# A change to a kernel

A Trainium2 kernel in raw Bass. Each change is traced through the code before it is run; then its result is given, and at the end why.

## The inputs

From the reference program:

~~~python
D_MODEL = 1024
BATCH = 1
SEQ = 256
DEPTH = 2
SSD_EXPAND = 2
SSD_INNER = SSD_EXPAND * D_MODEL
SSD_HEAD_DIM = 64
SSD_HEADS = SSD_INNER // SSD_HEAD_DIM
SSD_GROUPS = 4
SSD_STATE = 128
SSD_CONV = 5
SSD_CHUNK = 128
SSD_CONV_CH = SSD_INNER + 2 * SSD_GROUPS * SSD_STATE
DIFF_HEAD_DIM = 64
DIFF_HEADS = D_MODEL // (2 * DIFF_HEAD_DIM)
DIFF_WIDTH = DIFF_HEADS * 2 * DIFF_HEAD_DIM
Q_BLOCK = 128
ROPE_THETA = 10000.0
MEM_TOKENS = 256
CROSS_HEADS = 4
CROSS_HEAD_DIM = D_MODEL // CROSS_HEADS
CROSS_WIDTH = CROSS_HEADS * CROSS_HEAD_DIM
N_BRANCH = 3
IN_COLS = (SSD_INNER + SSD_CONV_CH + 2 * SSD_HEADS + 4 * DIFF_WIDTH
           + 2 * CROSS_WIDTH + N_BRANCH * D_MODEL)
DEEPNORM_ALPHA = (2 * DEPTH) ** 0.25
DEEPNORM_BETA = (8 * DEPTH) ** -0.25
NORM_EPS = 1e-5
N_META = 16
CONV_GROUPS = 8
CONV_GROUP_DIM = 64
D_CONV = CONV_GROUPS * CONV_GROUP_DIM
CONV_WIDTH = 3
MLA_HEADS = 8
QK_NOPE = 64
QK_ROPE = 32
V_HEAD = 64
Q_LORA = 256
KV_LORA = 128
NEG_INF = -1e30
def setup_inputs(seed=0):
    out = dict(first_inputs(seed))
    for name, value in second_inputs(seed + 1).items():
        if name != "x":
            out[name + "_2"] = value
    return out
def setup_inputs(seed=0):
    import zlib
    import numpy as np
    out = dict(_drawn_inputs(seed))
    spreads = {}
    factors = {'mem': 6.403,
     'conv_b': 8.0,
     'd_skip': 8.0,
     'ssd_norm_w': 8.0,
     'diff_lam': 8.0,
     'diff_norm_w': 8.0,
     'w_mem_kv': 6.037,
     'w_br_cross': 6.103,
     'gate_b': 8.0,
     'ln_g': 3.697,
     'ln_b': 3.611,
     'mix_b_gate_2': 8.0,
     'q_norm_g_2': 8.0,
     'kv_norm_g_2': 8.0}
    for name, (base, spread) in spreads.items():
        noise = np.random.default_rng([zlib.crc32(name.encode()), seed]).standard_normal(out[name].shape)
        drawn = base * np.exp(spread * noise) if base else spread * noise
        out[name] = __import__('jax').numpy.asarray(drawn.astype(out[name].dtype))
    for name, factor in factors.items():
        out[name] = (out[name] * factor).astype(out[name].dtype)
    return out
~~~

## The kernel

This version passes the check below. Parts that the changes do not touch are left out, as marked.

~~~python
import math
from contextlib import ExitStack
import concourse.bass as bass
from concourse import mybir
import numpy as np
F32 = mybir.dt.float32
F32R = mybir.dt.float32r
I32 = mybir.dt.int32
ACT = mybir.ActivationFunctionType
ALU = mybir.AluOpType
AXX = mybir.AxisListType.X
ds = bass.ds
P = 128
D = 1024
KT = D // P
DEPTH = 2
SEQ = 256
META = 16
TOK2 = META + SEQ
TOK_TILES = [(0, 128), (128, 128), (256, 16)]
SSD_INNER, SSD_HEADS, GROUPS, HEADS_PER_GROUP = 2048, 32, 4, 8
# ... lines 22 to 30 left out
CONV_TAPS, CONV_TILES = 5, 24
DIFF_DIM, CROSS_DIM = 64, 256
ALPHA = (2 * DEPTH) ** 0.25
# ... lines 34 to 37 left out
D_FF = 2816
FT = D_FF // P
# ... lines 40 to 45 left out
PB_CONVB, PB_NORM, PB_GATE, PB_LNG, PB_LNB, PB_DNW = 0, 24, 40, 64, 72, 80
PB_ROWS = 81
PA_ROWS = CONV_TAPS * CONV_TILES
PC_LNG, PC_LNB, PC_GATE, PC_CONV, PC_QN, PC_KVN = 0, 24, 48, 64, 76, 78
PC_ROWS = 79
K_ID = 0
K_MU = K_ID + P
K_ML = K_MU + 2 * P
K_ONES = K_ML + 2 * P
# ... lines 55 to 59 left out
K_CAUS = K_SIN2 + TOK2
K_CAUS2 = K_CAUS + 3 * P
# ... lines 62 to 64 left out
K_COLS = K_SUB + P
# ... lines 66 to 70 left out
SETUP_H = 15
L1_Q, L1_H = 42, 80
A_Q, B_Q, C_Q, D_Q = 0, 16, 32, 40
A_H, B_H, C_H, D_H = 0, 32, 64, 76
# ... lines 75 to 78 left out
M1_H, M3_H, M4_H, M5_H, F2_H = 26, 34, 54, 62, 66
# ... lines 80 to 121 left out
def build(nc, a):
    ctx = ExitStack()
    with ctx:
        def sb(name, shape, dt=F32):
            return ctx.enter_context(nc.sbuf_tensor(name, shape, dt))
        def sem(name):
            return ctx.enter_context(nc.semaphore(name))
# ... lines 129 to 134 left out
        const = sb("const", [P, K_COLS])
        xT = sb("xT", [P, KT, TOK2])
        x_hi = sb("x_hi", [P, KT, TOK2], F32R)
# ... lines 138 to 142 left out
        scratch, scratch_r = overlaid("scratch", [P, SCRATCH])
# ... lines 144 to 149 left out
        skip_all = sb("skip_all", [P, DEPTH, SSD_HEADS])
        skip = sb("skip", [P, DEPTH, 16])
        cosT = sb("cosT", [P, SEQ])
        sinT = sb("sinT", [P, SEQ])
        lam = sb("lam", [P, DEPTH, 8])
        dt_tok = sb("dt_tok", [P, 2, 64])
# ... lines 156 to 161 stand in the diff
            return buf[:, at:at + n * w].rearrange("p (n w) -> p n w", w=w)
        ident = const[:, K_ID:K_ID + P]
        ones = const[:, K_ONES:K_ONES + P]
        mu, ml = const[:, K_MU:K_MU + 2 * P], const[:, K_ML:K_ML + 2 * P]
        y_ssd = view(big, 0, 16, SEQ)
        y_diff = view(big, 4096, 8, SEQ)
# ... lines 168 to 195 left out
        conv_in = cut(6, SEQ + 4)
        expo = view(scratch, 0, 2, 768)
        xbc = cut(6, SEQ)
# ... lines 199 to 202 left out
        cum_row = cut(2, SEQ)
        decay = cut(2, 768)
        y_tmp = cut(1, SEQ)[:, 0, :]
        y_sq = cut(2, SEQ)
# ... lines 207 to 239 left out
        hi_ready = sem("weights_hi_ready")
        lo_ready = sem("weights_lo_ready")
        gd = sem("tile_done")
# ... lines 243 to 255 stand in the diff
        S = {n: sem(n) for n in names.split()}
        block = ctx.enter_context(nc.Block())
        def rows(w):
# ... lines 259 to 265 left out
        def _(sp):
            sp.dma_start(const[:, :], a["constants"]).then_inc(tabs_in, 16)
# ... lines 268 to 270 left out
            def unit(Q, u, l, *pieces):
                moves = [(raw[:, u % RAW, k0:k0 + nk, c0:c0 + n], wcols(name, l, wk, nk, c, n)) for k0, nk, c0, n, name, wk, c in pieces]
                sp.wait_ge(lo_ready, 4 * Q + 2 * u + (LO_CREDIT - 2))
                for dst, src in moves:
                    sp.dma_start(dst, src).then_inc(wr[u % RAW], 16)
# ... lines 276 to 280 left out
            with sp.Fori(0, DEPTH) as l:
                L = l * L1_Q
# ... lines 283 to 311 left out
            with sp.Fori(0, DEPTH) as l:
                L = l * L2_Q + BASE2_Q
# ... lines 314 to 331 left out
                feed_forward(l, L + F2_Q, "ffn2_w_up_2", "ffn2_w_down_2")
            for t in range(2):
                for b in range(2):
# ... lines 335 to 340 stand in the diff
            def bank(T, k):
                pe.wait_ge(gf[k % 2], T + k // 2 + 1)
            def tile(T, k, out, pairs):
                bank(T, k)
                n = len(pairs)
                for j, (w, x) in enumerate(pairs):
                    m = mm(out, w, x, start=(j == 0), stop=(j == n - 1))
                return m.then_inc(gd, 1)
            def read(T, k):
                pe.wait_ge(gf[k % 2], T + k // 2 + 2)
            def split(Q, p):
                pe.wait_ge(lo_ready, 4 * Q + p + 1 + LO_CREDIT)
# ... lines 353 to 357 left out
            def proj(Q, T, k, p, x, n=SEQ, j0=0, nk=KT, ready=None):
                bank(T, k)
                split(Q, p)
                for j in range(j0, j0 + nk):
                    if ready is not None:
                        pe.wait_ge(S["x_ready"], ready + j + 1)
                    m = passes(ps[k % 2][:, 0:n], p % PARTS, j, x, j, j == j0, j == j0 + nk - 1)
                return m.then_inc(gd, 1)
            x1 = (x_hi[:, :, META:TOK2], x_lo[:, :, META:TOK2])
# ... lines 367 to 410 left out
            tri_le, tri_ge = mu[:, 0:P], ml[:, P:2 * P]
            with pe.Fori(0, DEPTH) as l:
                L, LH = l * L1_Q, l * L1_H + SETUP_H
                pe.wait_ge(S["x_full"], l + 1)
                for t in range(2):
                    for j in range(KT):
                        m = mm(ps[2 + t][:, 0:64], xT[:, j, META + t * P:META + (t + 1) * P],
# ... lines 418 to 433 stand in the diff
                        for j in range(4):
                            m = pe.transpose(ps[2 + t][:, j * P:(j + 1) * P], xbc[:, j, t * P:(t + 1) * P], ident)
                        m.then_inc(S["xs_turned"], 1)
                    pe.wait_ge(S["conv_ready"], G * 6 + 6)
# ... lines 438 to 453 stand in the diff
                        if j >= 2:
                            pe.wait_ge(S["expo_ready"], G * 8 + j - 1)
                        sel = const[0:8, K_ID + j:K_ID + j + 1].to_broadcast([8, P])
                        for d in range(2):
                            m = mm(ps[2 + j % 2][:, d * SEQ:(d + 1) * SEQ], sel, cum_row[0:8, d, :], start=True, stop=True)
                        m.then_inc(S["bc_done"], 1)
                    def head(j):
                        p = j // 2
                        if j % 2 == 0 and p >= 2:
                            pe.wait_ge(S["y_gated"], G * 4 + p - 1)
                        pe.wait_ge(S["w_ready"], G * 8 + j + 1)
# ... lines 465 to 469 left out
                        mm(out[:, 0:P], x[0], w[:, 384:512], start=False, stop=False, skip_group_check=True)
                        mm(out, x[1], w[:, 512:768], start=False, stop=True, skip_group_check=True).then_inc(S["y_done"], 1)
# ... lines 472 to 486 stand in the diff
                        bank(T, k)
                        split(Q, p + 1)
# ... lines 489 to 613 left out
            with pe.Fori(0, DEPTH) as l:
                L, LH, NL = l * L2_Q + BASE2_Q, l * L2_H + BASE2_H, l * 3 + DEPTH
# ... lines 616 to 700 left out
        def _(act):
            def fn(out, in_, f, **kw):
                return act.activation(out, in_, f, **kw)
            def copy(out, in_, scale=1.0):
                return act.activation(out, in_, ACT.Copy, scale=scale)
            def done(T, k):
                act.wait_ge(gd, T * 2 + k + 1)
            def split(Q, p):
                if p % 2 == 0:
                    act.wait_ge(wr[p // 2 % RAW], (Q + p // PARTS + 1) * UNIT_INC)
                copy(w_hi[:, p % PARTS, :, :], raw[:, p // 2 % RAW, :, (p % 2) * P:(p % 2 + 1) * P]).then_inc(hi_ready, 1)
# ... lines 712 to 724 stand in the diff
                    fn(squares[:, o, 0:n], xT[:, o, c], ACT.Square).then_inc(S["sq_ready"], 1)
                act.wait_ge(S["off_done"], NL + 1)
                fn(off2[:, 0:n], ps[4][:, 0:n], ACT.Square).then_inc(S["off_squared"], 1)
                act.wait_ge(S["var_ready"], NL + 1)
# ... lines 729 to 735 stand in the diff
            def spread(src, n):
                return src.unsqueeze(0).to_broadcast([P, n])
            load(pos_i, spread(a["positions"][0], SEQ))
            for l in range(DEPTH):
                load(rows_a[0:PA_ROWS, l, :], a["conv_w"][l].rearrange("k (t p) -> (k t) p", p=P))
                for at, src in ((PB_CONVB, a["conv_b"][l]), (PB_NORM, a["ssd_norm_w"][l]), (PB_LNG, a["ln_g"][l]),
# ... lines 742 to 786 left out
            fn(cosT[:, :], red[:, 1, :], ACT.Sin).then_inc(S["rope_ready"], 1)
            with act.Fori(0, DEPTH) as l:
                L, LH = l * L1_Q, l * L1_H + SETUP_H
                for p in range(PARTS):
                    split(L + A_Q, p)
                act.wait_ge(S["dt_pre"], l + 1)
                fn(dt_x[:, 2, :], dt_x[:, 1, :], ACT.Exp).then_inc(S["dt_exp"], 1)
                with act.Fori(0, GROUPS) as g:
                    Q, T, G = L + g * 4 + A_Q, LH + g * 8 + A_H, l * GROUPS + g
                    def conv_tanh(j):
                        act.wait_ge(S["conv_acc"], G * 6 + j + 1)
                        if j >= 2:
                            act.wait_ge(S["conv_ready"], G * 6 + j - 1)
                        fn(xbc_t[:, j % 2, :], xbc[:, j, :], ACT.Tanh).then_inc(S["conv_tanh"], 1)
# ... lines 801 to 806 stand in the diff
                    conv_tanh(5)
                    def z_tanh(j):
# ... lines 809 to 823 stand in the diff
                        act.wait_ge(S["bc_done"], G * 8 + j + 1)
                        for d, t, to, of in cuts:
                            m = fn(expo[:, j % 2, to], ps[2 + j % 2][:, of], ACT.Relu, scale=-1.0, bias=cum_group[:, t, d, j:j + 1])
                        m.then_inc(S["expo_ready"], 1)
                        act.drain()
                        if j >= 2:
                            act.wait_ge(S["y_done"], G * 8 + j - 1)
                        fn(decay[:, j % 2, :], expo[:, j % 2, :], ACT.Exp, scale=-1.0).then_inc(S["decay_ready"], 1)
                    def gate(j):
                        done(T, 10 + j)
                        fn(gate1[:, ds(g * 6 + j, 1), :].rearrange("p a s -> p (a s)"), ps[j % 2][:, 0:SEQ], ACT.Tanh, scale=0.5,
                           bias=pb_[:, ds(l * PB_ROWS + g * 6 + (PB_GATE + j), 1)]).then_inc(gf[j % 2], 1)
# ... lines 836 to 857 stand in the diff
                with act.Fori(0, 4) as i:
                    Q, T, N = L + i * 4 + B_Q, LH + i * 8 + B_H, l * 4 + i
                    def evac(k, out, scale=1.0):
                        done(T, k)
                        copy(out, ps[k % 2][:, 0:SEQ], scale).then_inc(gf[k % 2], 1)
# ... lines 863 to 871 left out
                    def exps(h):
                        for c in range(2):
                            b = 2 * h + c
                            act.wait_ge(S["s_max"], N * 4 + b + 1)
                            for t in range(2):
                                m = fn(prob[b][:, t, :], ps[2 + b][:, t * SEQ:(t + 1) * SEQ], ACT.Exp,
                                       bias=stats[:, 2 * b + t:2 * b + t + 1], accum_out=stats[:, 8 + 2 * b + t:9 + 2 * b + t])
# ... lines 879 to 906 left out
                    fn(o_sq, ps[2][:, :], ACT.Square).then_inc(S["o_squared"], 1)
                    done(T, 15)
                    fn(cg_t[:, 1, :], ps[1][:, 0:SEQ], ACT.Tanh, scale=0.5).then_inc(S["cg_tanh"], 1)
                    split(Q, 19)
                    act.wait_ge(S["cturned"], N + 1)
                    copy(pcT.rearrange("p a b -> p (a b)"), ps[5][:, :]).then_inc(S["cT_ready"], 1)
                    act.wait_ge(S["o_var"], N + 1)
                    fn(o_rs, o_rs2, ACT.Sqrt).then_inc(S["o_rsq"], 1)
                act.wait_ge(S["ssd_ready"], l + 1)
                for c in range(8):
# ... lines 917 to 919 left out
                    copy(y_hi[:, 4 * c:4 * c + 4, :], y_all[:, 4 * c:4 * c + 4, :]).then_inc(S["y_hi_ready"], 1)
                with act.Fori(0, 4) as i:
                    Q, T = L + i * 2 + C_Q, LH + i * 3 + C_H
                    for p, k in ((4, 0), (5, 1), (6, 0), (7, 1), (8, 2), (9, 3), (10, 4), (11, 5)):
                        split_after(Q, T, k, p)
                    act.wait_ge(S["merged_sum"], l * 4 + i + 1)
# ... lines 926 to 933 stand in the diff
                        done(T + i * 2, j)
                        fn(ff_t[:, j, :], ps[j][:, 0:TOK2], ACT.Tanh, scale=0.5).then_inc(S["ff_tanh"], 1)
                        split(Q + i, j + 4)
                    for j in range(2):
                        split_after(Q + i, T + i * 2, 2 + j, j + 6)
                        act.wait_ge(gf[j], T + i * 2 + 3)
# ... lines 940 to 946 stand in the diff
                    else:
# ... lines 948 to 955 stand in the diff
                    split(L, p)
                feed_forward(l * 2, L, LH, NL, row + PC_LNB, PARTS)
                Q, T = L + M1_Q, LH + M1_H
                def evac(T, k, out, scale=1.0, m=P):
                    done(T, k)
                    copy(out, ps[k % 2][0:m, 0:TOK2], scale).then_inc(gf[k % 2], 1)
# ... lines 962 to 965 left out
                fn(lat_sq, lat_raw, ACT.Square).then_inc(S["lat_squared"], 1)
# ... lines 967 to 972 left out
                fn(lat_rs[:, 0:2, :], lat_rs[:, 0:2, :], ACT.Sqrt).then_inc(S["lrs_ready"], 1)
# ... lines 974 to 980 left out
                with act.Fori(0, 4) as i:
                    Q, T, N = L + i + M3_Q, LH + i * 5 + M3_H, l * 4 + i
                    def gate(j):
                        done(T, 6 + j)
                        fn(gate2[:, ds(i * 4 + j, 1), :].rearrange("p a s -> p (a s)"), ps[j % 2][:, 0:TOK2], ACT.Tanh, scale=0.5,
                           bias=pc_[:, ds(row + i * 4 + (PC_GATE + j), 1)]).then_inc(gf[j % 2], 1)
                        split(Q, j + 4)
# ... lines 988 to 1013 left out
                    copy(y2_hi[:, ds(i + 4, 1), :].rearrange("p a s -> p (a s)"), ps[2][:, 0:TOK2]).then_inc(S["mla_hi"], 1)
                with act.Fori(0, 2) as i:
                    Q, T = L + i + M4_Q, LH + i * 4 + M4_H
                    for j in range(2):
                        for p in (2 * j, 2 * j + 1):
                            split_after(Q, T, 2 * p + 1, p + 4)
                        act.wait_ge(S["merged_sum"], l * 4 + i * 2 + (4 * DEPTH + j + 1))
                        copy(x_hi[:, ds(i * 4 + 2 * j, 2), :], m_sum2).then_inc(S["merged_hi"], 1)
# ... lines 1022 to 1029 stand in the diff
                done(T, k)
                copy(out_tok[:, k // 2, (k % 2) * 512:(k % 2) * 512 + 512], ps[k % 2][:, :]).then_inc(gf[k % 2], 1)
        @block.vector
        def _(v):
            tt, ts, stt = v.tensor_tensor, v.tensor_scalar, v.scalar_tensor_tensor
            taps, pb_, pc_ = [t[:, :, :].rearrange("p l n -> p (l n)") for t in (pa_all, pb_all, pc_all)]
            def done(T, k):
                v.wait_ge(gd, T * 2 + k + 1)
            def read(T, k):
                v.wait_ge(gf[k % 2], T + k // 2 + 2)
# ... lines 1040 to 1045 left out
            def x_rest(h):
                t = slice(4 * h, 4 * h + 4)
                tt(x_lo[:, t, :], xT[:, t, :], xh_f[:, t, :], ALU.subtract).then_inc(S["x_ready"], 4)
            def split(Q, p):
                v.wait_ge(hi_ready, 4 * Q + p + 1)
                tt(w_lo[:, p % PARTS, :, :], raw[:, p // 2 % RAW, :, (p % 2) * P:(p % 2 + 1) * P], wh_f[:, p % PARTS, :, :],
                   ALU.subtract).then_inc(lo_ready, 1)
            for s in (gf[0], gf[1], S["att_ready"], S["cross_ready"], S["mla_ready"]):
                v.sem_inc(s, 1)
            v.sem_inc(lo_ready, LO_CREDIT)
            for h in range(2):
# ... lines 1057 to 1063 stand in the diff
            v.wait_ge(params_in, 16 * PARAM_LOADS)
            v.wait_ge(tabs_in, 16)
            li = lam_in.rearrange("p l (a b c) -> p (l a) b c", a=2, b=2)
            tt(lam_tmp.rearrange("p l (a c) -> p (l a) c", a=4)[:, 0:2 * DEPTH, :], li[:, :, 0, :], li[:, :, 1, :], ALU.mult)
            v.drain()
            v.tensor_reduce(stats[:, 0:2 * DEPTH], lam_tmp.rearrange("p l (a c) -> p (l a) c", a=4)[:, 0:2 * DEPTH, :], AXX,
                            ALU.add).then_inc(S["lam_dot"], 1)
# ... lines 1071 to 1091 left out
            for c in (C1, C2, C3):
                v.drain()
                stt(an, red[:, 3, :], -c, an, ALU.mult, ALU.add)
            v.drain()
            ts(red[:, 0, :], an, PI_DOWN, -PI_DOWN, ALU.min, ALU.max)
            ts(red[:, 2, :], an, math.pi / 2, -TWO_PI, ALU.is_gt, ALU.mult)
            v.drain()
# ... lines 1099 to 1105 stand in the diff
                    stt(xT[:, o, c], xT[:, o, c], scale, p, ALU.mult, ALU.add).then_inc(gf[o % 2], 1)
                else:
                    tt(xT[:, o, c], xT[:, o, c], p, ALU.add).then_inc(gf[o % 2], 1)
            def centre(NL, scale, n):
                c = slice(TOK2 - n, TOK2)
                v.wait_ge(S["mean_done"], NL + 1)
                for h in range(2):
                    t = xT[:, 3 * h:3 * h + 3, c]
                    tt(t, t, wide(ps[2][:, 0:n], 3), ALU.subtract).then_inc(S["centred"], 1)
# ... lines 1115 to 1117 left out
            def layer_norm(NL, g_col, b_col, params, n):
                c = slice(TOK2 - n, TOK2)
                def less_offset(h):
                    t = xT[:, 4 * h:4 * h + 4, c]
                    tt(t, t, wide(ps[4][:, 0:n], 4), ALU.subtract)
                v.wait_ge(S["off_squared"], NL + 1)
                less_offset(0)
                v.wait_ge(S["var_done"], NL + 1)
                tt(rstd[:, 0:n], ps[3][:, 0:n], off2[:, 0:n], ALU.subtract).then_inc(S["var_ready"], 1)
                less_offset(1)
                v.wait_ge(S["rstd_ready"], NL + 1)
                v.reciprocal(rstd[:, 0:n], rstd_in[:, 0:n])
                v.drain()
                def lower(o):
                    v.wait_ge(S["x_hi_ready"], NL * KT + KT + o + 1)
                    stt(x_lo[:, o, c], xT[:, o, c], params[:, ds(b_col + o, 1)], xh_f[:, o, c], ALU.add,
                        ALU.subtract).then_inc(S["x_ready"], 1)
                for o in range(KT):
                    stt(xT[:, o, c], xT[:, o, c], params[:, ds(g_col + o, 1)], rstd[:, 0:n], ALU.mult,
                        ALU.mult).then_inc(S["ln_scaled"], 1)
                    if o >= 2:
# ... lines 1139 to 1151 stand in the diff
                nega_l = flat(neg_a[:, ds(l, 1), :])
                for t in range(2):
                    v.wait_ge(S["dt_done"], l * 2 + t + 1)
                    tt(dt_x[:, 0, t * 64:(t + 1) * 64], ps[2 + t][:, 0:64], bias_l, ALU.add)
                v.drain()
                stt(dt_x[:, 1, :], dt_x[:, 0, :], -1.0, dt_x[:, 0, :], ALU.mult, ALU.min).then_inc(S["dt_pre"], 1)
                v.wait_ge(S["dt_exp"], l + 1)
# ... lines 1159 to 1179 left out
                with v.Fori(0, GROUPS) as g:
                    Q, T, G = L + g * 4 + A_Q, LH + g * 8 + A_H, l * GROUPS + g
                    v.drain()
                    for d in range(2):
                        m = v.tensor_copy(a_group[:, :, d, :], a_tok[:, :, ds(g * 8 + d * 32, 8)])
                    m.then_inc(S["a_staged"], 1)
                    v.memset(conv_in[:, :, 0:2], 0.0)
                    v.memset(conv_in[:, :, 2 + SEQ:4 + SEQ], 0.0)
# ... lines 1188 to 1199 stand in the diff
                        v.wait_ge(S["conv_tanh"], G * 6 + j + 1)
                        stt(xbc[:, j, :], xbc_t[:, j % 2, :], 1.0, xbc[:, j, :], ALU.add, ALU.mult).then_inc(S["conv_ready"], 1)
                    def z_silu_tile(j):
                        v.wait_ge(S["z_tanh"], G * 4 + j + 1)
                        stt(z_silu[:, j, :], z_t[:, j % 2, :], 1.0, ps[j % 2][:, 0:SEQ], ALU.add, ALU.mult).then_inc(gf[j % 2], 1)
                    for j in range(6):
                        conv(j)
                        split(Q, j + 4)
                        if j:
# ... lines 1209 to 1215 stand in the diff
                    tt(cb[:, 0:256], ps[6][:, 0:256], mu, ALU.mult)
                    tt(cb[:, 256:384], ps[6][:, 384:512], mu[:, 0:P], ALU.mult)
                    tt(cb[:, 384:512], ps[6][:, 0:128], ml[:, P:2 * P], ALU.mult)
                    tt(cb[:, 512:768], ps[6][:, 256:512], ml, ALU.mult)
# ... lines 1220 to 1222 left out
                    def weigh(j):
                        v.wait_ge(S["decay_ready"], G * 8 + j + 1)
# ... lines 1225 to 1228 left out
                    def gate_y(p):
                        v.drain()
                        v.wait_ge(S["y_done"], G * 8 + 2 * p + 2)
                        stt(y_tmp, xbc[:, p, :], skip.rearrange("p l t -> p (l t)")[:, ds(l * 16 + g * 4 + p, 1)],
                            ps[4 + 2 * (p % 2)][:, 0:SEQ], ALU.mult, ALU.add)
                        v.drain()
                        stt(flat(y_ssd[:, ds(g * 4 + p, 1), :]), y_tmp, 0.5, z_silu[:, p, :], ALU.mult,
# ... lines 1236 to 1248 stand in the diff
                with v.Fori(0, 4) as i:
                    v.wait_ge(S["ssd_rs"], l + 1)
                    for j in range(4):
                        y = flat(y_ssd[:, ds(i * 4 + j, 1), :])
                        stt(y, y, pb_[:, ds(l * PB_ROWS + i * 4 + (PB_NORM + j), 1)], rs_ssd[:, 0, :], ALU.mult, ALU.mult)
                v.drain()
                v.sem_inc(S["ssd_ready"], 1)
                with v.Fori(0, 4) as i:
# ... lines 1257 to 1259 left out
                    for n in range(4):
# ... lines 1261 to 1265 left out
                        tt(qk[:, n, :], rope_t[:, 0, :], rope_t[:, 1, :], ALU.add).then_inc(S["qk_ready"], 1)
# ... lines 1267 to 1322 left out
                for c in range(8):
                    v.wait_ge(S["y_hi_ready"], l * 8 + c + 1)
                    t = slice(4 * c, 4 * c + 4)
                    tt(y_lo[:, t, :], y_all[:, t, :], y_hi[:, t, :].bitcast(F32), ALU.subtract).then_inc(S["y_split"], 1)
                with v.Fori(0, 4) as i:
                    Q, T = L + i * 2 + C_Q, LH + i * 3 + C_H
                    v.drain()
                    for b in range(3):
                        for o in range(2):
                            done(T, 2 * b + o)
                            stt(part[:, 2 * b + o, :], flat(gate1[:, ds(i * 2 + b * KT + o, 1), :]), 1.0, ps[o][:, 0:SEQ],
                                ALU.add, ALU.mult).then_inc(gf[o], 1)
# ... lines 1335 to 1337 left out
                    tt(part[:, 0:2, :], part[:, 0:2, :], part[:, 2:4, :], ALU.add)
                    v.drain()
                    tt(m_sum, part[:, 0:2, :], part[:, 4:6, :], ALU.add).then_inc(S["merged_sum"], 1)
                    v.drain()
                    v.wait_ge(S["merged_hi"], l * 4 + i + 1)
                    tt(x_lo[:, ds(i * 2, 2), META:TOK2], m_sum, xh_f[:, ds(i * 2, 2), META:TOK2], ALU.subtract).then_inc(S["merged_ready"], 1)
# ... lines 1344 to 1350 stand in the diff
            def feed_forward(f, Q, T, NL, g_col, b_col, ahead):
                with v.Fori(0, FT // 2) as i:
                    for j in range(2):
                        v.drain()
                        v.wait_ge(S["ff_tanh"], f * FT + i * 2 + j + 1)
                        stt(ff_g[:, j, :], ff_t[:, j, :], 1.0, ps[j][:, 0:TOK2], ALU.add, ALU.mult).then_inc(gf[j], 1)
                        split(Q + i, j + 4)
                    v.drain()
                    for j in range(2):
# ... lines 1360 to 1362 left out
                        v.wait_ge(S["h_hi_ready"], f * FT + i * 2 + j + 1)
                        tt(flat(h_lo[:, ds(i * 2 + j, 1), :]), ff_h[:, j, :], flat(hh_f[:, ds(i * 2 + j, 1), :]),
                           ALU.subtract).then_inc(S["h_ready"], 1)
                for n in range(4):
                    for r in range(6):
# ... lines 1368 to 1374 stand in the diff
            with v.Fori(0, DEPTH) as l:
                L, LH, NL, row = l * L2_Q + BASE2_Q, l * L2_H + BASE2_H, l * 3 + DEPTH, l * PC_ROWS
                for p in range(PARTS):
                    split(L, p)
                feed_forward(l * 2, L, LH, NL, row + PC_LNG, row + PC_LNB, PARTS)
# ... lines 1380 to 1409 left out
                for n in range(3):
                    v.drain()
                    for k in range(4):
                        tap = pc_[:, ds(row + (PC_CONV + 4 * n + k), 1)]
# ... lines 1414 to 1422 left out
                with v.Fori(0, 4) as i:
# ... lines 1424 to 1455 left out
                    tt(flat(y2_lo[:, ds(i + 4, 1), :]), ps[2][:, 0:TOK2], flat(mla_f[:, ds(i, 1), :]), ALU.subtract).then_inc(S["mla_ready"], 1)
                with v.Fori(0, 2) as i:
                    Q, T = L + i + M4_Q, LH + i * 4 + M4_H
                    for j in range(2):
                        v.drain()
                        for o in range(2):
                            for b in range(2):
                                done(T, 4 * j + 2 * o + b)
                                stt(part2[:, 2 * b + o, :], flat(gate2[:, ds(i * 4 + (b * KT + 2 * j + o), 1), :]), 1.0,
                                    ps[b][:, 0:TOK2], ALU.add, ALU.mult).then_inc(gf[b], 1)
                            split(Q, 2 * j + o + 4)
                        v.drain()
                        tt(m_sum2, part2[:, 0:2, :], part2[:, 2:4, :], ALU.add).then_inc(S["merged_sum"], 1)
                        v.drain()
                        v.wait_ge(S["merged_hi"], l * 4 + i * 2 + (4 * DEPTH + j + 1))
                        t = ds(i * 4 + 2 * j, 2)
                        tt(x_lo[:, t, :], m_sum2, xh_f[:, t, :], ALU.subtract).then_inc(S["merged_ready"], 1)
# ... lines 1473 to 1479 stand in the diff
_INS = ["x", "mem", "positions", "w_in", "conv_w", "conv_b", "dt_bias", "a_log", "d_skip", "ssd_norm_w", "diff_lam",
        "diff_norm_w", "w_mem_kv", "w_br_ssd", "w_br_diff", "w_br_cross", "gate_b", "w_out", "ln_g", "ln_b",
# ... lines 1482 to 1499 left out
~~~

## The check

Each version is built for the chip and then run in the instruction-level simulator with its race detector on. The run must end, and the outputs must be finite and agree with the reference within bounds. A version can fail by a data race, a semaphore race, a deadlock, NaN or inf, wrong values, a read of memory that it has not written, or a refusal by the build. The simulator fills memory that was never written with NaN and refuses most reads of bytes that still belong to an earlier tile. The race detector takes semaphore waits and drains, with what follows from them, as order. Queue order serves between TensorE's matmuls and transposes, except in the row-tile case below; on another engine it does not order a compute instruction's write after an earlier compute instruction's read, whatever the distance. It also counts as data races, when nothing orders them, two engines on one PSUM bank and 32-partition quadrant, reads included; two matmuls from different row tiles of one tiling mode into one bank and quadrant; and two Pool instructions in which different Q7 cores both read or both write the same 16 partitions, the cores being counted from each operand's start partition. A wait on an engine's compute instruction covers its earlier compute instructions. Most reads of SBUF or PSUM bytes last written under another tensor's name are refused, padding included.

## Change 1, to the kernel above

~~~diff
--- before.py
+++ after.py
@@ -156,6 +156,7 @@
         a_tok = sb("a_tok", [P, 2, 64])
         cum_group = sb("cum_group", [P, 2, 2, 8])
         a_group = sb("a_group", [P, 2, 2, 8])
+        norm_bias = sb("norm_bias", [P, KT])
         stats = sb("stats", [P, 64])
         ps = [ctx.enter_context(nc.psum_tensor(f"ps{i}", [P, 512], F32)) for i in range(8)]
         def view(buf, at, n, w):
@@ -243,13 +244,13 @@
         gf = [sem(f"bank_free{i}") for i in range(2)]
         out_done = sem("out_done")
         params_in = sem("params_in")
-        names = ("x_hi_ready mem_hi_ready rope_ready x_ready dt_done dt_pre dt_exp a_staged row_done row_ready conv_acc "
+        names = ("x_hi_ready mem_hi_ready rope_ready x_ready dt_done dt_pre dt_exp a_staged row_done row_ready first_tap conv_acc "
                  "conv_tanh conv_ready z_tanh xs_turned xs_ready cb_done bc_done expo_ready decay_ready w_ready y_done "
                  "y_gated y_squared ssq_done ssd_var ssd_rs ssd_ready "
                  "rot_done qk_ready s_done s_max p_ready mix_ready mix_turned mixT_ready pv_done o_squared osum_done "
                  "o_var o_rsq att_ready dg_tanh cg_tanh cs_done cs_max cp_ready cn_ready "
                  "cturned cT_ready cpv_done cross_ready "
-                 "y_hi_ready y_split merged_sum merged_hi merged_ready mean_done centred sq_ready off_done off_squared var_done var_ready rstd_ready ln_scaled x_full "
+                 "y_hi_ready y_split merged_sum merged_hi merged_ready mean_done centred sq_ready off_done off_squared var_done var_ready rstd_ready ln_scaled bias_ready x_full "
                  "ff_tanh h_hi_ready h_ready down_part mla_weights conv2_made conv2_hi mla_hi conv2_ready lat_squared lsum_done lvar_ready lrs_ready lat_ready "
                  "krot_done kr_ready qrot_done q_ready s2_done s2_masked s2_max "
                  "lam_dot lam_exp nega_exp angles_ready p2_ready p2_norm p2_turned p2T_ready pv2_done mla_ready out_ready")
@@ -335,6 +336,19 @@
                     sp.wait_ge(gf[b], BASE2_H + DEPTH * L2_H + t + 2)
                 sp.dma_start(a["out"][0, t * P:(t + 1) * P, :], out_tok[:, t, :]).then_inc(out_done, 16)
             sp.wait_ge(out_done, 32)
+        @block.gpsimd
+        def _(pool):
+            def add_bias(NL, n):
+                pool.wait_ge(S["bias_ready"], NL + 1)
+                for o in range(KT):
+                    pool.wait_ge(S["x_ready"], NL * KT + KT + o + 1)
+                    x = xT[:, o, TOK2 - n:TOK2]
+                    m = pool.tensor_tensor(x, x, norm_bias[:, o:o + 1].to_broadcast([P, n]), ALU.add)
+                m.then_inc(S["x_full"], 1)
+            with pool.Fori(0, DEPTH) as l:
+                add_bias(l, SEQ)
+            with pool.Fori(0, 3 * DEPTH) as n:
+                add_bias(n + DEPTH, TOK2)
         @block.tensor
         def _(pe):
             mm = pe.matmul
@@ -418,16 +432,27 @@
                                w_dt[:, ds(l, 1), j, :].rearrange("p a c -> p (a c)"), start=(j == 0), stop=(j == KT - 1))
                     m.then_inc(S["dt_done"], 1)
                 mm(ps[5][:, 0:SEQ], ones, const[:, K_CAUS2:K_CAUS2 + SEQ], start=True, stop=False, skip_group_check=True)
-                def square_sum(p):
+                def square_sum(p, squared):
+                    pe.wait_ge(S["y_squared"], squared)
                     mm(ps[5][:, 0:SEQ], ones, y_sq[:, p % 2, :], start=False, stop=False, skip_group_check=True).then_inc(S["ssq_done"], 1)
                 with pe.Fori(0, GROUPS) as g:
                     Q, T, G = L + g * 4 + A_Q, LH + g * 8 + A_H, l * GROUPS + g
                     pe.wait_ge(S["x_ready"], l * KT + KT)
-                    for k in range(2):
+                    for k in range(4):
                         proj(Q, T, k, k, x1)
-                    pe.wait_ge(S["y_squared"], G * 4 + 1)
-                    square_sum(1)
-                    for k in range(2, 8):
+                    for p in (2, 3):
+                        square_sum(p, G * 4 + p - 1)
+                    pe.wait_ge(S["a_staged"], G + 1)
+                    for d, t, parts in ((0, 0, ((tri_le, 0),)), (0, 1, ((ones, 0), (tri_le, 1))),
+                                        (1, 1, ((tri_ge, 1),)), (1, 0, ((ones, 1), (tri_ge, 0)))):
+                        for j, (w, src) in enumerate(parts):
+                            mm(ps[4][:, (2 * t + d) * 8:(2 * t + d + 1) * 8], w, a_group[:, src, d, :],
+                               start=(j == 0), stop=(j == len(parts) - 1))
+                    mm(ps[7][0:8, 0:SEQ], a_group[:, 0, 0, :], mu, start=True, stop=False)
+                    mm(ps[7][0:8, P:SEQ], a_group[:, 1, 0, :], tri_le, start=False, stop=True)
+                    mm(ps[7][0:8, SEQ:2 * SEQ], a_group[:, 1, 1, :], ml, start=True, stop=False)
+                    mm(ps[7][0:8, SEQ:SEQ + P], a_group[:, 0, 1, :], tri_ge, start=False, stop=True).then_inc(S["row_done"], 1)
+                    for k in range(4, 9):
                         proj(Q, T, k, k, x1)
                     pe.wait_ge(S["conv_ready"], G * 6 + 4)
                     for t in range(2):
@@ -438,16 +463,6 @@
                     for t in range(2):
                         m = mm(ps[6][:, t * SEQ:(t + 1) * SEQ], xbc[:, 4, t * P:(t + 1) * P], xbc[:, 5, :], start=True, stop=True)
                     m.then_inc(S["cb_done"], 1)
-                    pe.wait_ge(S["a_staged"], G + 1)
-                    for d, t, parts in ((0, 0, ((tri_le, 0),)), (0, 1, ((ones, 0), (tri_le, 1))),
-                                        (1, 1, ((tri_ge, 1),)), (1, 0, ((ones, 1), (tri_ge, 0)))):
-                        for j, (w, src) in enumerate(parts):
-                            mm(ps[4][:, (2 * t + d) * 8:(2 * t + d + 1) * 8], w, a_group[:, src, d, :],
-                               start=(j == 0), stop=(j == len(parts) - 1))
-                    mm(ps[7][0:8, 0:SEQ], a_group[:, 0, 0, :], mu, start=True, stop=False)
-                    mm(ps[7][0:8, P:SEQ], a_group[:, 1, 0, :], tri_le, start=False, stop=True)
-                    mm(ps[7][0:8, SEQ:2 * SEQ], a_group[:, 1, 1, :], ml, start=True, stop=False)
-                    mm(ps[7][0:8, SEQ:SEQ + P], a_group[:, 0, 1, :], tri_ge, start=False, stop=True).then_inc(S["row_done"], 1)
                     pe.wait_ge(S["xs_ready"], G * 2 + 2)
                     pe.wait_ge(S["row_ready"], G + 1)
                     def spread_rows(j):
@@ -472,15 +487,15 @@
                     spread_rows(0)
                     spread_rows(1)
                     for j in range(HEADS_PER_GROUP):
-                        proj(Q, T, 8 + j, 8 + j, x1)
+                        if j < 7:
+                            proj(Q, T, 9 + j, 9 + j, x1)
                         head(j)
                         if j + 2 < HEADS_PER_GROUP:
                             spread_rows(j + 2)
-                        if j in (3, 5, 7):
-                            pe.wait_ge(S["y_squared"], G * 4 + (j - 3) // 2 + 2)
-                            square_sum((j - 3) // 2)
-                pe.wait_ge(S["y_squared"], l * 16 + 17)
-                square_sum(3)
+                        if j in (5, 7):
+                            square_sum((j - 5) // 2, G * 4 + (j - 5) // 2 + 3)
+                for p in (2, 3):
+                    square_sum(p, l * 16 + p + 15)
                 with pe.Fori(0, 4) as i:
                     Q, T, N = L + i * 4 + B_Q, LH + i * 8 + B_H, l * 4 + i
                     def token_tile(k, p, t, x):
@@ -712,13 +727,14 @@
             def split_after(Q, T, k, p):
                 done(T, k)
                 split(Q, p)
-            def first_squares(NL, n):
+            def first_squares(NL, b_col, params, n):
+                copy(norm_bias[:, :], params[:, ds(b_col, KT)]).then_inc(S["bias_ready"], 1)
                 c = slice(TOK2 - n, TOK2)
                 for h in range(2):
                     act.wait_ge(S["centred"], NL * 2 + h + 1)
                     t = slice(3 * h, 3 * h + 3)
                     fn(squares[:, t, 0:n], xT[:, t, c], ACT.Square).then_inc(S["sq_ready"], 1)
-            def layer_norm(T, NL, eps, b_col, params, n):
+            def layer_norm(T, NL, eps, n):
                 c = slice(TOK2 - n, TOK2)
                 for o in range(SUB, KT):
                     act.wait_ge(gf[o % 2], T + o // 2 + 2)
@@ -729,7 +745,7 @@
                 fn(rstd_in[:, 0:n], rstd[:, 0:n], ACT.Sqrt, bias=const[:, K_EPS + eps:K_EPS + eps + 1]).then_inc(S["rstd_ready"], 1)
                 for o in range(KT):
                     act.wait_ge(S["ln_scaled"], NL * KT + o + 1)
-                    fn(x_hi[:, o, c], xT[:, o, c], ACT.Identity, bias=params[:, ds(b_col + o, 1)]).then_inc(S["x_hi_ready"], 1)
+                    fn(x_hi[:, o, c], xT[:, o, c], ACT.Identity, bias=norm_bias[:, o:o + 1]).then_inc(S["x_hi_ready"], 1)
             taps, pb_, pc_ = [t[:, :, :].rearrange("p l n -> p (l n)") for t in (pa_all, pb_all, pc_all)]
             def load(dst, src):
                 act.dma_start(dst, src).then_inc(params_in, 16)
@@ -801,6 +817,10 @@
                     for j in range(6):
                         done(T, j)
                         copy(conv_in[:, j, 2:2 + SEQ], ps[j % 2][:, 0:SEQ]).then_inc(gf[j % 2], 1)
+                        act.drain()
+                        first = g * 4 + j if j < 4 else g + 16 + 4 * (j - 4)
+                        fn(xbc[:, j, :], conv_in[:, j, 0:SEQ], ACT.Identity, scale=taps[:, ds(l * PA_ROWS + first, 1)],
+                           bias=pb_[:, ds(l * PB_ROWS + first + PB_CONVB, 1)]).then_inc(S["first_tap"], 1)
                         split(Q, j + 4)
                         if j:
                             conv_tanh(j - 1)
@@ -809,15 +829,14 @@
                         done(T, 6 + j)
                         fn(z_t[:, j % 2, :], ps[j % 2][:, 0:SEQ], ACT.Tanh, scale=0.5).then_inc(S["z_tanh"], 1)
                         split(Q, 6 + j + 4)
-                    z_tanh(0)
-                    z_tanh(1)
+                    act.wait_ge(S["row_done"], G + 1)
+                    copy(cum_group[:, :, :, :].rearrange("p t d h -> p (t d h)"), ps[4][:, 0:32])
+                    copy(cum_row[0:8, :, :].rearrange("p d s -> p (d s)"), ps[7][0:8, :]).then_inc(S["row_ready"], 1)
+                    for j in range(3):
+                        z_tanh(j)
                     for t in range(2):
                         act.wait_ge(S["xs_turned"], G * 2 + t + 1)
                         copy(xs_tok[:, t, :], ps[2 + t][:, :]).then_inc(S["xs_ready"], 1)
-                    act.wait_ge(S["row_done"], G + 1)
-                    copy(cum_group[:, :, :, :].rearrange("p t d h -> p (t d h)"), ps[4][:, 0:32])
-                    copy(cum_row[0:8, :, :].rearrange("p d s -> p (d s)"), ps[7][0:8, :]).then_inc(S["row_ready"], 1)
-                    act.drain()
                     cuts = ((0, 0, slice(0, 256), slice(0, 256)), (0, 1, slice(256, 384), slice(128, 256)),
                             (1, 0, slice(384, 512), slice(256, 384)), (1, 1, slice(512, 768), slice(256, 512)))
                     def decays(j):
@@ -836,22 +855,20 @@
                         split(Q, 10 + j + 4)
                     def square(p):
                         act.wait_ge(S["y_gated"], G * 4 + p + 1)
-                        if p >= 2:
-                            act.wait_ge(S["ssq_done"], l * 17 + g * 4 + p)
+                        act.wait_ge(S["ssq_done"], l * 18 + g * 4 + p + 1)
                         fn(y_sq[:, p % 2, :], y_ssd[:, ds(g * 4 + p, 1), :].rearrange("p a s -> p (a s)"),
                            ACT.Square).then_inc(S["y_squared"], 1)
                     decays(0)
                     decays(1)
                     for j in range(HEADS_PER_GROUP):
-                        if j < 2:
-                            z_tanh(2 + j)
-                        else:
-                            gate(j - 2)
+                        if j == 0:
+                            z_tanh(3)
+                        elif j < 7:
+                            gate(j - 1)
+                        if j in (3, 5, 7):
+                            square((j - 3) // 2)
                         if j + 2 < HEADS_PER_GROUP:
                             decays(j + 2)
-                        if j in (3, 5):
-                            square(j // 2 - 1)
-                    square(2)
                     square(3)
                 act.wait_ge(S["ssd_var"], l + 1)
                 fn(rs_ssd[:, 0, :], rs_ssd[:, 1, :], ACT.Sqrt).then_inc(S["ssd_rs"], 1)
@@ -926,8 +943,8 @@
                     copy(x_hi[:, ds(i * 2, 2), META:TOK2], m_sum).then_inc(S["merged_hi"], 1)
                 for o in range(4):
                     split_after(L + D_Q, LH + D_H, o, o + 4)
-                first_squares(l, SEQ)
-                layer_norm(LH + D_H, l, 0, l * PB_ROWS + PB_LNB, pb_, SEQ)
+                first_squares(l, l * PB_ROWS + PB_LNB, pb_, SEQ)
+                layer_norm(LH + D_H, l, 0, SEQ)
             def feed_forward(f, Q, T, NL, b_col, ahead):
                 with act.Fori(0, FT // 2) as i:
                     for j in range(2):
@@ -940,7 +957,7 @@
                         copy(h_hi[:, ds(i * 2 + j, 1), :].rearrange("p a s -> p (a s)"), ff_h[:, j, :]).then_inc(S["h_hi_ready"], 1)
                 for r in range(4 * 6 - 4 + ahead):
                     if r == 20:
-                        first_squares(NL, TOK2)
+                        first_squares(NL, b_col, pc_, TOK2)
                     n, u, o = r // 6, r % 6 // 2, r % 2
                     if u < 2:
                         act.wait_ge(S["down_part"], f * 16 + (4 * n + 2 * u + o + 1))
@@ -948,8 +965,8 @@
                         done(T + FT + n, o)
                     split(Q + DN_Q, r + 4)
                 if not ahead:
-                    first_squares(NL, TOK2)
-                layer_norm(T + FT, NL, 1, b_col, pc_, TOK2)
+                    first_squares(NL, b_col, pc_, TOK2)
+                layer_norm(T + FT, NL, 1, TOK2)
             with act.Fori(0, DEPTH) as l:
                 L, LH, NL, row = l * L2_Q + BASE2_Q, l * L2_H + BASE2_H, l * 3 + DEPTH, l * PC_ROWS
                 for p in range(PARTS):
@@ -1022,8 +1039,8 @@
                 for o in range(KT):
                     split_after(L + M5_Q, LH + M5_H, o, o + 4)
                     if o == SUB:
-                        first_squares(NL + 1, TOK2)
-                layer_norm(LH + M5_H, NL + 1, 0, row + (PC_LNB + KT), pc_, TOK2)
+                        first_squares(NL + 1, row + (PC_LNB + KT), pc_, TOK2)
+                layer_norm(LH + M5_H, NL + 1, 0, TOK2)
                 feed_forward(l * 2 + 1, L + F2_Q, LH + F2_H, NL + 2, row + (PC_LNB + 2 * KT), 0)
             T = BASE2_H + DEPTH * L2_H
             for k in range(4):
@@ -1057,7 +1074,7 @@
                 v.wait_ge(S["x_hi_ready"], 4 * h + 4)
                 x_rest(h)
             v.sem_inc(S["x_full"], 1)
-            v.sem_inc(S["y_squared"], 1)
+            v.sem_inc(S["y_squared"], 2)
             for f in range(KT):
                 v.wait_ge(S["mem_hi_ready"], f + 1)
                 tt(mem_lo[:, f, :], ps[f % 2][:, 0:SEQ], mem_hi[:, f, :].bitcast(F32), ALU.subtract).then_inc(gf[f % 2], 1)
@@ -1099,7 +1116,9 @@
             stt(red[:, 1, :], an, math.pi / 2, red[:, 2, :], ALU.add, ALU.add)
             v.drain()
             ts(red[:, 1, :], red[:, 1, :], PI_DOWN, -PI_DOWN, ALU.min, ALU.max).then_inc(S["angles_ready"], 1)
-            def sum_tile(T, o, scale, n):
+            def sum_tile(T, NL, o, scale, n):
+                if o == 0:
+                    v.wait_ge(S["x_full"], NL + 1)
                 done(T, o)
                 c, p = slice(TOK2 - n, TOK2), ps[o % 2][:, 0:n]
                 if o < SUB:
@@ -1139,13 +1158,10 @@
                         lower(o - 2)
                 lower(KT - 2)
                 lower(KT - 1)
-                for o in range(KT):
-                    m = ts(xT[:, o, c], xT[:, o, c], params[:, ds(b_col + o, 1)], None, ALU.add)
-                m.then_inc(S["x_full"], 1)
             v.wait_ge(S["rope_ready"], 1)
             with v.Fori(0, DEPTH) as l:
                 L, LH = l * L1_Q, l * L1_H + SETUP_H
-                v.memset(y_sq[:, 1, :], 0.0)
+                v.memset(y_sq, 0.0)
                 for p in range(PARTS):
                     split(L + A_Q, p)
                 bias_l = flat(dt_bias[:, ds(l, 1), :])
@@ -1188,12 +1204,12 @@
                     v.drain()
                     def conv(j):
                         first = g * 4 + j if j < 4 else g + 16 + 4 * (j - 4)
-                        read(T, j)
+                        v.wait_ge(S["first_tap"], G * 6 + j + 1)
                         c = xbc[:, j, :]
                         tap = lambda n: taps[:, ds(l * PA_ROWS + first + n * CONV_TILES, 1)]
-                        ts(c, conv_in[:, j, 0:SEQ], tap(0), pb_[:, ds(l * PB_ROWS + first + PB_CONVB, 1)], ALU.mult, ALU.add)
                         for n in range(1, CONV_TAPS):
-                            v.drain()
+                            if n > 1:
+                                v.drain()
                             m = stt(c, conv_in[:, j, n:n + SEQ], tap(n), c, ALU.mult, ALU.add)
                         m.then_inc(S["conv_acc"], 1)
                     def conv_silu(j):
@@ -1209,7 +1225,7 @@
                             conv_silu(j - 1)
                     v.drain()
                     conv_silu(5)
-                    for j in range(2):
+                    for j in range(3):
                         z_silu_tile(j)
                         split(Q, j + 10)
                     v.wait_ge(S["cb_done"], G + 1)
@@ -1236,13 +1252,14 @@
                             ALU.mult).then_inc(S["y_gated"], 1)
                     for j in range(HEADS_PER_GROUP):
                         weigh(j)
-                        if j < 2:
-                            z_silu_tile(2 + j)
-                        split(Q, 12 + j)
+                        if j == 0:
+                            z_silu_tile(3)
+                        if j < 7:
+                            split(Q, 13 + j)
                         if j in (2, 4, 6):
                             gate_y(j // 2 - 1)
                     gate_y(3)
-                v.wait_ge(S["ssq_done"], l * 17 + 17)
+                v.wait_ge(S["ssq_done"], l * 18 + 18)
                 ts(rs_ssd[:, 0, :], ps[5][:, 0:SEQ], 1.0 / SSD_INNER, NORM_EPS, ALU.mult, ALU.add)
                 v.drain()
                 v.reciprocal(rs_ssd[:, 1, :], rs_ssd[:, 0, :]).then_inc(S["ssd_var"], 1)
@@ -1344,7 +1361,7 @@
                 for o in range(KT):
                     if o == SUB:
                         centre(l, 2 * ALPHA, SEQ)
-                    sum_tile(LH + D_H, o, 2 * ALPHA, SEQ)
+                    sum_tile(LH + D_H, l, o, 2 * ALPHA, SEQ)
                     if o < 4:
                         split(L + D_Q, o + 4)
                 layer_norm(l, l * PB_ROWS + PB_LNG, l * PB_ROWS + PB_LNB, pb_, SEQ)
@@ -1368,7 +1385,7 @@
                         if n == 3 and r == 2:
                             centre(NL, 4 * ALPHA, TOK2)
                         if r >= 4:
-                            sum_tile(T + FT, 2 * n + r - 4, 4 * ALPHA, TOK2)
+                            sum_tile(T + FT, NL, 2 * n + r - 4, 4 * ALPHA, TOK2)
                         if 6 * n + r < 20 + ahead:
                             split(Q + DN_Q, 6 * n + r + 4)
                 layer_norm(NL, g_col, b_col, pc_, TOK2)
@@ -1473,7 +1490,7 @@
                 for o in range(KT):
                     if o == SUB:
                         centre(NL + 1, 2 * ALPHA, TOK2)
-                    sum_tile(LH + M5_H, o, 2 * ALPHA, TOK2)
+                    sum_tile(LH + M5_H, NL + 1, o, 2 * ALPHA, TOK2)
                     split(L + M5_Q, o + 4)
                 layer_norm(NL + 1, row + (PC_LNG + KT), row + (PC_LNB + KT), pc_, TOK2)
                 feed_forward(l * 2 + 1, L + F2_Q, LH + F2_H, NL + 2, row + (PC_LNG + 2 * KT), row + (PC_LNB + 2 * KT), 0)
~~~

### Trace

1. The diff in order.
 - Declarations: `norm_bias` [P, 8] (32 bytes per partition); semaphores `first_tap` and `bias_ready`.
 - Pool block: `add_bias` adds the norm offset to `xT` in place and increments `x_full`.
 - PE: `square_sum` takes its own wait; four projections, two sums, the cumulative matmuls (`ps[4]`, `ps[7]`), then projections 4..8; 9..15 inside the head loop; two sums at the layer's end.
 - Act `first_squares` copies the bias into `norm_bias`; `layer_norm` reads it there.
 - Act conv: drain, then tap 0 from `conv_in` into `xbc`, incrementing `first_tap`.
 - Act: cumulative copies moved ahead of `z_tanh`, a drain removed, gates and squares shifted, `ssq_done` counted by 18.
 - Vector: `y_squared` starts at 2; `sum_tile` waits `x_full`; the bias loop goes; `y_sq` is cleared whole; conv starts at tap 1; `z_silu` and split indices shift.

2. Pool counts. `x_ready` starts at 8 from the two `x_rest` calls; norm 0's `lower(0)` makes 9, and Pool waits `NL*KT + KT + o + 1` = 9. NL runs 0, 1, then 2..7 through `n + DEPTH`, matching `l*3+DEPTH` plus 0, 1, 2. `lower(o)` comes after Act's `x_hi_ready`, so both other readers of that `xT` slice are done before Pool writes it. Both operands are SBUF, legal for Pool, and all start at partition 0, so each core keeps to its own 16 partitions. Closed.

3. Does Act's new `copy(norm_bias...)` overwrite the bias before Pool has read the old one? It precedes the `centred` wait. At D, Act has passed `split_after(..., 3, 7)`; tile 3 needs the bank freed by `sum_tile(1)`, which follows `v.wait_ge(S["x_full"], NL + 1)` at o == 0. That value includes Pool's previous `add_bias`. In the feed-forward calls `done(T + FT + 2, 1)` has passed already, and at M5 the call stands at o == SUB. Ordered by those waits. Act's later read as `bias` follows `var_ready`, which follows `sq_ready` and so covers the copy.

4. Squares. `y_squared` is 2 at the start. G=0: sums for p=2, 3 wait 1 and 2 and read zeros; the whole-`y_sq` memset precedes Vector's `split(L + A_Q, p)`, whose `lo_ready` PE needs for projection 0. `square(0)` makes 3, which `square_sum(0, G*4+3)` awaits; `square(1)` makes 4. At G=1 the waits are 5 and 6, met by `square(2)` and `square(3)`. The layer's end wants 17 and 18, and 2+16 is 18. `ssq_done` gains 4 per group plus 2, 18 in all; `square(p)` waits `g*4+p+1`, exactly the sum that read its slot. Consistent.

5. Could these orders deadlock? PE j=5 needs `square(0)`, issued at Act j=3, which needs `gate_y(0)` at Vector j=2, hence heads 0 and 1. Act j=7 `square(2)` needs `ssq_done` g*4+3 from PE j=5. Act j=3 `gate(2)` needs tile 12, PE's 9+3, whose bank is freed by `gate(0)` at Act j=1. Split indices on Act: 4..9, 10..13, 14..19; on Vector: 4..9, 10..12, 13..19. No cycle appears.

6. The moved matmuls into `ps[4]`: does Vector's `gate_y(2)` of the previous group still read it? `square_sum(2)` waits the square that follows that `y_gated`, and it stands just before these matmuls. `ps[6]` is guarded likewise by `square_sum(3)`. Within the group loop, `ps[7]` is read only by Act's `cum_row` copy, which PE waited for through `row_ready`.

7. The removed `act.drain()`: `cum_group` is written by Act and read as `bias` in `decays(0)`. The next copy increments `row_ready`, PE waits it before `spread_rows`, and Act waits `bc_done`. The wait covers the earlier copy, so the order survives.

8. The new tap on Act: `fn(xbc[:, j, :], conv_in[:, j, 0:SEQ], ACT.Identity, ...)`. It reads columns 0..255. Columns 2..255 are Act's own copy, ordered by the new drain. Columns 0 and 1 are the left padding, written by Vector in every group: `v.memset(conv_in[:, :, 0:2], 0.0)`. Which wait makes Act follow that memset?
 - The memset carries no increment. The `a_staged` increment is on the copy before it, so waiting for it would not cover the memset, and Act does not wait for it.
 - Act's only wait for j=0 is `done(T, 0)`, that is, PE's projection 0.
 - Projection 0 needs `x_ready` from the last norm, `gf[0] >= T+1` from earlier tiles, and `lo_ready` for part 0. For g=0 that split is done in the loop before the group loop; for g>=1 it is the previous group's part 16, since Q advances 4 units of four parts. Vector issues either one before this group's memset.
 - Act's last waits in the previous group are `y_gated` from `gate_y(3)` and `ssq_done`, both earlier than the memset.
 So nothing orders the pair for j=0.

9. For j=1 the tap comes before `conv_tanh(0)`, and `done(T, 1)` needs nothing later from Vector, so it is loose as well. After that tap, `conv_tanh(0)` waits `conv_acc`, which follows Vector's drain and the memset, so j >= 2 is safe. The old code did this tap on Vector behind `v.drain()`; its move to Act took the padding read away from that drain.

10. Is the memset a harmless rewrite of zeros? `expo = view(scratch, 0, 2, 768)` is cut from the same `scratch` as `conv_in`, and the memset is repeated each group, so stale padding could also alter values. In any case write and read touch the same bytes from two engines. The right-hand pad, columns 258 and 259, is read only by Vector's taps 3 and 4, behind its drain. Act's write of `xbc` follows the previous group's last reader through `y_gated`.

11. Weighing. The Pool norm, the squares, the bank reuse and the removed drain all hold up. The unordered pair `memset(conv_in[:, :, 0:2])` and Act's first tap for j=0 and 1 exists in every group, from the first one, whatever the timing. Stale padding in the first group is possible on some schedules only, and ranks below. The forecast is a data race between Vector and Act on the padding columns of `conv_in`.

Verdict before the run: it fails with a data race (chance of passing: 5 in 100).

### Result

The version failed with a data race.

~~~text
RaceCondition: Single-core race (core 0)
WRITE(scratch) without proper synchronization with prior op READ(scratch) which is Activation instruction #90, but this WRITE is only synchronized with Activation instructions through #88.
Prior Instruction I-6102 : ACT Activation out=[dt.float32@scratch_set+1560:[[10368, 128], [1, 256]]] in=[dt.float32@scratch_set:[[10368, 128], [1, 256]], dt.float32@pb_all_set:R[Activation_tmp_6092][[162, 128], [1, 1]], dt.float32@pa_all_set:R[Activation_tmp_6100][[240, 128], [1, 1]], 0] func=ActivationFunctionType.Identity  update:S[first_tap]++1
Current Instruction I-8118 : DVE Memset out=[dt.float32@scratch_set:[[10368, 128], [260, 6], [1, 2]]] mode=Const constant=0 
~~~

## Trying a fix

Step 8 found it: I-8118 is the DVE memset of `conv_in` columns 0:2, I-6102 the j=0 tap incrementing `first_tap`, #90 beyond the covered #88. Act must wait for that memset; carrying `a_staged` on the following memset covers both pads, and one wait covers j=1 too.

~~~diff
--- before.py
+++ after.py
@@ -815,4 +815,5 @@
                             act.wait_ge(S["conv_ready"], G * 6 + j - 1)
                         fn(xbc_t[:, j % 2, :], xbc[:, j, :], ACT.Tanh).then_inc(S["conv_tanh"], 1)
+                    act.wait_ge(S["a_staged"], G + 1)
                     for j in range(6):
                         done(T, j)
@@ -1199,7 +1200,6 @@
                     for d in range(2):
                         m = v.tensor_copy(a_group[:, :, d, :], a_tok[:, :, ds(g * 8 + d * 32, 8)])
-                    m.then_inc(S["a_staged"], 1)
                     v.memset(conv_in[:, :, 0:2], 0.0)
-                    v.memset(conv_in[:, :, 2 + SEQ:4 + SEQ], 0.0)
+                    v.memset(conv_in[:, :, 2 + SEQ:4 + SEQ], 0.0).then_inc(S["a_staged"], 1)
                     v.drain()
                     def conv(j):
~~~

Each group still adds one to `a_staged`, so PE's wait for G + 1 keeps its count and Act's equals it. Act's wait then puts both memsets before every tap; the next group's memset follows Vector's six `first_tap` waits. The memset needs nothing from Act's current group, so no cycle appears, though lines before Vector's group loop are left out. The larger risk is a second fault among the moved matmuls, squares or Pool adds. Chance of passing: 83 in 100.

The patched version passed the check.

The run confirms that the reported pair is ordered once `a_staged` sits on the second memset and Act waits for G + 1, and no second fault showed; the patched version was not run on a chip. It cures the fault and keeps the tap on Act. The order is slightly wider than the fault needs: Act's copy of tile 0 now waits for the pads as well, though it writes neither, and PE's wait on `a_staged` now covers both memsets too. The wait could stand directly before the first tap instead.

## Why change 1 failed

The deciding rule is the check's: only waits and drains, with what follows from them, order a Vector write and an Act read. The Trainium skill's architecture page likewise says engines run in parallel and meet only through semaphores. Before the change tap 0 was Vector's own `ts`, behind the memset and `v.drain()`. A chip could be harmed: `expo`, also cut from the start of `scratch`, covers columns 0 to 1535, so the tap could take the previous group's values as padding. No run shown here measures wrong values.

The trace in hindsight. The verdict before the run was right, and step 8 decided it by asking which wait puts Act behind the memset. It also noted that `a_staged` stood on the copy before the memset, which is what the patch changes. Step 9's extension to j=1 fits the printed waits, but the message does not name it.

The counts were recomputed: `x_ready` 8 then 9, `y_squared` 2 + 16 = 18, `ssq_done` 18 per layer. Steps 2, 4 and 5 hold, and the patched version passed with the Pool norm, the squares and the split order unchanged. Step 6's "read only by" for `ps[7]` rests partly on left-out lines. The stale padding of step 10 stays unmeasured.

To carry over. When a read of a padded buffer moves to another engine, check that the read is ordered after every write of the bytes it takes, the padding's as well as the body's, and that the next write of them is ordered after the read; the old engine's drain alone gives the new engine neither.
